# A change to a kernel

A Trainium2 kernel in raw Bass. Each change is traced through the code before it is run; then its result is given, and at the end why.

## The inputs

From the reference program:

~~~python
D_MODEL = 1024
BATCH = 1
SEQ = 256
DEPTH = 1
DEC_BATCH = 8
DEC_SEQ = 1
PAST_LEN = 2048
PAGE_SIZE = 128
SSD_HEADS = 16
SSD_HEADDIM = 64
SSD_D = SSD_HEADS * SSD_HEADDIM
SSD_GROUPS = 2
D_STATE = 128
CONV_W = 4
CONV_DIM = SSD_D + 2 * SSD_GROUPS * D_STATE
SSD_CHUNK = 64
HG_HEADS = 8
HG_DK = 128
HG_DV = 128
HG_D = HG_HEADS * HG_DV
HG_CHUNK = 32
D_MIX = SSD_D + HG_D
IN_SPLITS = (SSD_D, CONV_DIM, SSD_HEADS, HG_HEADS * HG_DK, HG_HEADS * HG_DK, HG_D, HG_D)
IN_COLS = sum(IN_SPLITS)
N_EGROUPS = 4
EXPERTS_PER_GROUP = 4
N_EXPERTS = N_EGROUPS * EXPERTS_PER_GROUP
EXPERT_FF = 512
TOP_K = 2
PLE_DIM = 256
EPS = 1e-6
kernel_name = 'hybrid_ssd_hgrn2_hmoe_decode_step'
~~~

The reference program's inputs, by name, type and shape:

~~~text
x_prompt: float32 [1, 256, 1024]
x_sample: float32 [8, 1, 1024]
state_ssm: float32 [1, 8, 16, 64, 128]
state_conv: float32 [1, 8, 3, 1536]
state_hgrn: float32 [1, 8, 8, 128, 128]
p_prompt: float32 [1, 1, 256, 256]
p_sample: float32 [1, 8, 1, 256]
norm_mix_w: float32 [1, 1024]
w_in: float32 [1, 1024, 6672]
conv_w: float32 [1, 4, 1536]
conv_b: float32 [1, 1536]
dt_bias: float32 [1, 16]
a_log: float32 [1, 16]
d_skip: float32 [1, 16]
ssd_norm_w: float32 [1, 1024]
lb_logits: float32 [2, 1024]
hg_norm_w: float32 [1, 1024]
w_out: float32 [1, 2048, 1024]
norm_ffn_w: float32 [1, 1024]
w_router_group: float32 [1, 1024, 4]
b_router_group: float32 [1, 4]
w_router_expert: float32 [1, 1024, 16]
b_router_expert: float32 [1, 4, 4]
w_exp_gate: float32 [1, 16, 1024, 512]
w_exp_up: float32 [1, 16, 1024, 512]
w_exp_down: float32 [1, 16, 512, 1024]
norm_ple_w: float32 [1, 1024]
w_ple_gate: float32 [1, 1024, 1024]
w_ple_proj: float32 [1, 256, 1024]
final_norm_w: float32 [1024]
~~~

## The kernel

This version passes the check below. Parts that the changes do not touch are left out, as marked.

~~~python
from contextlib import ExitStack
import concourse.bass as bass
import numpy as np
from concourse import mybir
ALU = mybir.AluOpType
ACT = mybir.ActivationFunctionType
AX = mybir.AxisListType
F32 = mybir.dt.float32
P = 128
D = 1024
NP_, NS = 256, 8
T = NP_ + NS
KT = D // P
H, HD, N = 16, 64, 128
G = 2
SD = H * HD
CONV = SD + 2 * G * N
# ... lines 18 to 26 stand in the diff
P_X, P_Q, P_F, P_V, P_G, P_Z = 0, 12, 20, 28, 36, 44
# ... lines 28 to 34 stand in the diff
    i = np.arange(P)
    row, col = i[:, None], i[None, :]
    c = np.zeros((P, K_N), np.float32)
    c[:, K_ID:K_ID + P] = row == col
    c[:, K_CAUSAL:K_CAUSAL + P] = row <= col
    c[:, K_ONES:K_ONES + P] = 1.0
    c[:, K_ONES + P:K_ONES + 2 * P] = row <= col
    c[:, K_AFTER:K_AFTER + P] = row > col
    for a in range(LEVELS):
        x = row ^ col
# ... lines 45 to 50 stand in the diff
        self.at = {}
    def add(self, *name):
# ... lines 53 to 60 stand in the diff
        a.add("xT", ft)
    v.add("prm")
    v.add("prmD")
# ... lines 64 to 68 left out
    for tt in range(2):
        for half in range(2):
# ... lines 71 to 85 left out
    for tt in range(2):
        for half in range(2):
            a.add("vtok", tt, half)
    for half in range(2):
        a.add("vs", half)
    for h in range(HH):
        for tt in range(2):
# ... lines 93 to 98 left out
    v.add("os")
# ... lines 100 to 102 left out
        v.add("on", h)
    for c in range(KT):
# ... lines 105 to 121 stand in the diff
    for i in range(2):
        a.add("pT", i)
# ... lines 124 to 127 left out
    for tt in range(3):
        for half in range(2):
            a.add("out", tt, half)
    return a, v
def build(nc, ins, outs, consts):
    ja, jv = make_jobs()
    ds = bass.ds
    def dram(name, shape):
# ... lines 136 to 141 stand in the diff
    w_pp = ins["w_ple_proj"][0].rearrange("(k p) c -> p k c", p=P)
    ctx = ExitStack()
    with ctx:
        def sb(name, shape):
            return ctx.enter_context(nc.sbuf_tensor(name, shape, F32))
        def sem(name):
            return ctx.enter_context(nc.semaphore(name))
        K = sb("K", [P, K_N])
        ident = K[:, K_ID:K_ID + P]
        ones = K[:, K_ONES:K_ONES + P]
        xT = sb("xT", [P, KT, T])
        hT = sb("hT", [P, KT, T])
        sq = sb("sq", [P, KT, T])
        prm = sb("prm", [P, R_N + 8])
        rstd = sb("rstd", [P, 2, T])
        arena = sb("arena", [P, ARENA])
        used = [0]
        def carve(*shape, at=None):
            if at is not None:
                used[0] = at
            n = int(np.prod(shape))
            v = arena[:, used[0]:used[0] + n]
            used[0] += n
            assert used[0] <= ARENA, used[0]
            if len(shape) == 1:
                return v
            names = "abcd"[:len(shape)]
            return v.rearrange(f"p ({' '.join(names)}) -> p {' '.join(names)}",
# ... lines 170 to 179 stand in the diff
        CBm = carve(G, 384)
        AM = carve(2, H, P)
# ... lines 182 to 198 left out
        KL = carve(2, NP_)
# ... lines 200 to 202 left out
        stage_h = carve(HH, DV)
        S2 = carve(2, HH, DV)
# ... lines 205 to 222 stand in the diff
        def small(*shape):
            n = int(np.prod(shape))
            v = smalls[:, sm[0]:sm[0] + n]
            sm[0] += n
            assert sm[0] <= 900
# ... lines 228 to 252 left out
        lbe = small(3, HH)
        dpair = small(2)
# ... lines 255 to 263 stand in the diff
        a_full, a_took = sem("a_full"), sem("a_took")
        v_full, v_took = sem("v_full"), sem("v_took")
        ld_k = sem("ld_k")
        ld_x = sem("ld_x")
        ld_p = sem("ld_p")
        ld_s = sem("ld_s")
        ld_r = sem("ld_r")
        w_slot = [sem("w_slot0"), sem("w_slot1")]
        sq_done, sd_done, norm_done = sem("sq_done"), sem("sd_done"), sem("norm_done")
        dve = sem("dve")
        ea_ready = sem("ea_ready")
        conv_done = sem("conv_done")
        silu_done = sem("silu_done")
        sp = sem("softplus")
        dt_ready = sem("dt_ready")
# ... lines 279 to 285 left out
        xds_ready = sem("xds_ready")
        u1_ready, u1_used = sem("u1_ready"), sem("u1_used")
# ... lines 288 to 293 stand in the diff
        vs_out, vb_in = sem("vs_out"), [sem("vb_in0"), sem("vb_in1")]
        s2_in = [sem("s2_in0"), sem("s2_in1")]
        s2_new, s2_out = sem("s2_new"), [sem("s2_out0"), sem("s2_out1")]
        s2_pe = sem("s2_pe")
        u2_ready = sem("u2_ready")
# ... lines 299 to 308 stand in the diff
        @block.sync
        def _(eng):
            eng.dma_start(K[:, :], consts).then_inc(ld_k, 16)
            for i, (t0, n) in enumerate(TOK):
                src = ins["x_prompt"][0, t0:t0 + n] if i < 2 else ins["x_sample"][:, 0]
                eng.dma_start(xtok[0:n, i], src).then_inc(ld_x, 16)
            def w_group(slot, group, col, after):
                if after is not None:
                    eng.wait_ge(a_full, after)
                eng.dma_start(W[:, slot].rearrange("p (k c) -> p k c", k=KT),
                              w_in[:, :, col]).then_inc(w_slot[slot], 16)
# ... lines 320 to 326 left out
            for g in range(2):
                w_group((11 + g) % 2, None, slice(C_Z + 512 * g, C_Z + 512 * g + 512),
                        PROJ0 + 4 * (10 + g))
            for g in range(4):
                if g < 2:
                    eng.wait_ge(a_full, PROJ0 + 4 * (12 + g))
                else:
# ... lines 334 to 359 stand in the diff
                eng.dma_start(dst, ostage[0:n, tt]).then_inc(o_store, 16)
            eng.wait_ge(o_store, 48)
        @block.gpsimd
        def _(eng):
            for r, name, rows in ((R_CW, "conv_w", 48), (R_CB, "conv_b", 12), (R_SN, "ssd_norm_w", 8),
# ... lines 365 to 369 left out
                eng.dma_start(prow[r:r + rows], src).then_inc(ld_p, 16)
            eng.dma_start(prow[R_FIN:R_FIN + 8], ins["final_norm_w"].rearrange("(c p) -> c p", p=P)).then_inc(ld_p, 16)
            eng.dma_start(prow[R_LB:R_LB + 16], ins["lb_logits"].rearrange("r (c p) -> (r c) p", p=P)).then_inc(ld_p, 16)
            eng.dma_start(dpair[0:KT], ins["d_skip"][0].rearrange("(f h) -> f h", h=2)).then_inc(ld_p, 16)
            eng.dma_start(crow[0:24], ins["state_conv"][0].rearrange("b k c -> (b k) c")).then_inc(ld_p, 16)
            eng.dma_start(wdt, w_in[:, :, C_DT:C_DT + H]).then_inc(ld_s, 16)
            eng.dma_start(dtb, ins["dt_bias"][0:1].to_broadcast([P, H])).then_inc(ld_s, 16)
            eng.dma_start(alog, ins["a_log"][0:1].to_broadcast([P, H])).then_inc(ld_s, 16)
            eng.dma_start(wr[:, :, 0:4], ins["w_router_group"][0].rearrange("(k p) c -> p k c", p=P)).then_inc(ld_r, 16)
            eng.dma_start(wr[:, :, 4:20], ins["w_router_expert"][0].rearrange("(k p) c -> p k c", p=P)).then_inc(ld_r, 16)
            eng.dma_start(rb[:, 0:4], ins["b_router_group"][0:1].to_broadcast([P, 4])).then_inc(ld_r, 16)
            eng.dma_start(rb[:, 4:20], ins["b_router_expert"][0:1].rearrange("o g e -> o (g e)").to_broadcast([P, E])
                          ).then_inc(ld_r, 16)
            eng.dma_start(outs[6][0, :, 0:2], ins["state_conv"][0, :, 1:3]).then_inc(store, 16)
            n_store = 1
            eng.wait_ge(v_took, jv["bcs"] + 1)
# ... lines 386 to 414 left out
            eng.wait_ge(a_took, ja["vs", 1] + 1)
# ... lines 416 to 420 left out
            eng.wait_ge(v_took, jv["y", KT - 1] + 1)
            for b in range(NS):
# ... lines 423 to 427 left out
                eng.dma_start(vb[:, s], v_rows[b:b + 1].to_broadcast([P, HH * DV])).then_inc(vb_in[s], 16)
                eng.dma_start(S2[:, s], ins["state_hgrn"][0, b].rearrange("h k v -> k h v")).then_inc(s2_in[s], 16)
# ... lines 430 to 436 left out
            eng.wait_ge(a_took, ja["sth", HH - 1] + 1)
            eng.dma_start(outs[4][0, 0].rearrange("h k v -> k h v"), stage_h).then_inc(store, 16)
            n_store += 1
# ... lines 440 to 445 stand in the diff
            def bank_a(n):
                if not isinstance(n, int) or n >= 4:
                    eng.wait_ge(a_took, n - 3)
            def open_a(*name):
                n = ja[name]
                bank_a(n)
                return bank[n % 4]
            def open_v(*name):
                n = jv[name]
                if n >= 4:
                    eng.wait_ge(v_took, n - 3)
                return bank[4 + n % 4]
            def norm(k):
# ... lines 459 to 462 left out
                last.then_inc(v_full, 1)
            eng.wait_ge(ld_k, 16)
            eng.wait_ge(ld_x, 48)
            for ft in range(KT):
# ... lines 467 to 469 left out
                last.then_inc(a_full, 1)
# ... lines 471 to 630 left out
            for g in range(G):
# ... lines 632 to 635 left out
                last.then_inc(v_full, 1)
            for h in range(HH):
                ps = open_v("on", h)
                eng.wait_ge(sq_m, 2)
                mm(ps[:, 0:T], ones, sq16[:, h], start=True, stop=True).then_inc(v_full, 1)
            eng.wait_ge(mixed, 16)
            for c in range(KT):
# ... lines 643 to 651 left out
                last.then_inc(v_full, 1)
# ... lines 653 to 655 left out
            ps = open_v("rt")
            for i, (t0, n) in enumerate(TOK):
# ... lines 658 to 713 stand in the diff
                    last = nc.tensor.transpose(ps[:, t0:t0 + n], ptok[0:n, i, c * P:(c + 1) * P], ident[0:n, 0:n])
# ... lines 715 to 722 stand in the diff
                    last = mm(ps[:, 0:T], w[:, k, (c % 4) * P:(c % 4 + 1) * P], hT[:, k], start=(k == 0), stop=(k == KT - 1))
                last.then_inc(a_full, 1)
                ps = open_v("pp", c)
                eng.wait_ge(a_took, ja["pT", 1] + 1)
                for k in range(2):
                    last = mm(ps[:, 0:T], wpp[:, k, c * P:(c + 1) * P], pT[:, k], start=(k == 0), stop=(k == 1))
                last.then_inc(v_full, 1)
            norm(3)
            eng.wait_ge(norm_done, 4 * KT)
            for i, (t0, n) in enumerate(TOK):
                for half in range(2):
# ... lines 734 to 736 left out
                    last.then_inc(a_full, 1)
        @block.scalar
        def _(eng):
            activation = nc.scalar.activation
            def full(*name):
                n = ja[name]
                eng.wait_ge(a_full, n + 1)
                return bank[n % 4]
            def norm(k):
                eng.wait_ge(norm_in[k][0], norm_in[k][1])
                activation(sq[:, :, :], xT[:, :, :], ACT.Square).then_inc(sq_done, 1)
# ... lines 748 to 808 left out
            def hg_head(h):
                hl = h % 2
                activation(PR[:, P_F + h, 0:NP_], full("o", h)[:, 0:NP_], ACT.Copy).then_inc(a_took, 1)
                activation(klt[:, hl].rearrange("p a b -> p (a b)"), full("klt", h)[:, 0:NP_], ACT.Copy).then_inc(a_took, 1)
                activation(stage_h[:, h], full("sth", h)[:, 0:DV], ACT.Copy).then_inc(a_took, 1)
# ... lines 814 to 816 left out
            for b in range(NS):
                eng.wait_ge(vb_in[b % 2], 16 * (b // 2 + 1))
                for h in range(HH):
# ... lines 820 to 822 left out
                    activation(U2[:, u % 2], vb[:, b % 2, h * DV:(h + 1) * DV], ACT.Copy,
                               scale=KK[:, h, NP_ + b:NP_ + b + 1]).then_inc(u2_ready, 1)
            zg = [PR[:, P_Z:P_Z + 8], PR[:, P_G:P_G + 8]]
            for z in zg:
                activation(z, z, ACT.Silu).then_inc(gate_silu, 1)
            eng.wait_ge(y_raw, 1)
            activation(sq16, PR[:, 0:8], ACT.Square).then_inc(sq_m, 1)
            eng.wait_ge(v_took, jv["yn", 1] + 1)
            activation(ms8[:, 2:4], ms8[:, 0:2], ACT.Sqrt).then_inc(sd_m, 1)
            eng.wait_ge(v_took, jv["os"] + 1)
            activation(sq16, PR[:, P_F:P_F + 8], ACT.Square).then_inc(sq_m, 1)
# ... lines 834 to 858 stand in the diff
            for c in range(KT):
                if c >= 2:
                    eng.wait_ge(v_took, jv["pp", c - 2] + 1)
                activation(gs[:, c % 2], full("pg", c)[:, 0:T], ACT.Sigmoid).then_inc(a_took, 1)
            norm(3)
            for i, (t0, n) in enumerate(TOK):
                for half in range(2):
                    activation(ostage[0:n, i, 512 * half:512 * half + 512], full("out", i, half)[0:n, :],
                               ACT.Copy).then_inc(a_took, 1)
        @block.vector
        def _(eng):
            own = [0]
            def link(ins_):
                own[0] += 1
                ins_.then_inc(dve, 1)
                eng.wait_ge(dve, own[0])
            def full(*name):
                n = jv[name]
                eng.wait_ge(v_full, n + 1)
                return bank[4 + n % 4]
            def took(*name):
                eng.wait_ge(v_took, jv[name] + 1)
            def tt(out, a, b, op=ALU.mult):
                return nc.vector.tensor_tensor(out, a, b, op)
            def ts(out, a, s1, op0, s2=None, op1=None):
                if op1 is None:
                    return nc.vector.tensor_scalar(out, a, s1, None, op0)
                return nc.vector.tensor_scalar(out, a, s1, s2, op0, op1)
            def stt(out, a, s, b, op0, op1):
                return nc.vector.scalar_tensor_tensor(out, a, s, b, op0, op1)
            def col(r):
                return prm[:, r:r + 1]
            def spread(x, n):
                rows = x.shape[0]
                return x.rearrange("p (h o) -> p h o", o=1).to_broadcast([rows, x.shape[1], n])
            def norm(k, row):
                ps = full("norm", k)
                ts(rstd[:, 0], ps[:, 0:T], 1.0 / D, ALU.mult, EPS, ALU.add).then_inc(v_took, 1)
                eng.wait_ge(sd_done, k + 1)
                link(nc.vector.reciprocal(rstd[:, 0], rstd[:, 1]))
                for ft in range(KT):
                    stt(hT[:, ft], xT[:, ft], col(row + ft), rstd[:, 0], ALU.mult, ALU.mult).then_inc(norm_done, 1)
# ... lines 901 to 1066 left out
            for g in range(G):
                ts(ms8[:, g], full("yn", g)[:, 0:T], 1.0 / (SD // G), ALU.mult, EPS, ALU.add).then_inc(v_took, 1)
            eng.wait_ge(sd_m, 1)
            link(nc.vector.reciprocal(ms8[:, 2:4], ms8[:, 2:4]))
            for f in range(KT):
                stt(y[:, f], y[:, f], col(R_SN + f), ms8[:, 2 + f // 4], ALU.mult, ALU.mult).then_inc(mixed, 1)
            eng.wait_ge(mixed, KT)
            for h in range(HH):
                ts(ms8[:, h], full("on", h)[:, 0:T], 1.0 / DV, ALU.mult, EPS, ALU.add).then_inc(v_took, 1)
# ... lines 1076 to 1078 left out
            for h in range(HH):
                stt(o[:, h], o[:, h], col(R_HN + h), ms8[:, h], ALU.mult, ALU.mult).then_inc(mixed, 1)
            for c in range(KT):
                tt(xT[:, c], xT[:, c], full("mix", c)[:, 0:T], ALU.add).then_inc(v_took, 1)
            norm(1, R_FFN)
            def bc(x, n=4):
                return x.rearrange("p (t o) -> p t o", o=1).to_broadcast([P, 3, n])
            def red(out, x, op):
                link(nc.vector.tensor_reduce(out, x, AX.X, op))
            def first_max(out, x, tmp, m):
                red(m, x, ALU.max)
                link(tt(tmp, x, bc(m), ALU.is_equal))
                link(tt(tmp, tmp, w4))
                red(m, tmp, ALU.max)
# ... lines 1093 to 1099 stand in the diff
            took("rt")
            lg = rt[:, :, 0:4]
            red(r1[:, 0], lg, ALU.max)
            tt(rs[:, 0], lg, bc(r1[:, 0]), ALU.subtract).then_inc(r_in, 1)
            link(tt(rs[:, 3], lg, rb[:, 0:4].rearrange("p (o e) -> p o e", o=1).to_broadcast([P, 3, 4]), ALU.add))
# ... lines 1105 to 1113 left out
            ohb = ohg.rearrange("p t (g o) -> p t g o", o=1).to_broadcast([P, 3, EG, EPG])
# ... lines 1115 to 1119 left out
            tt(rs[:, 8], rs[:, 7], bc(r1[:, 6]), ALU.subtract).then_inc(r_in, 1)
# ... lines 1121 to 1128 left out
            link(tt(rs[:, 10], rs[:, 9], bc(r1[:, 0])))
            link(tt(rs[:, 10], rs[:, 10], rs[:, 16]))
            red(r1[:, 1], rs[:, 10], ALU.add)
            link(nc.vector.reciprocal(r1[:, 2], r1[:, 1]))
# ... lines 1133 to 1157 stand in the diff
            for c in range(KT):
                ps = full("pp", c)
                eng.wait_ge(a_took, ja["pg", c] + 1)
                link(tt(gs[:, c % 2], gs[:, c % 2], ps[:, 0:T]))
# ... lines 1162 to 1169 left out
def kernel(**inputs):
# ... lines 1171 to 1173 left out
    arrays, ins = {}, {}
    for name in _INS:
        x = np.ascontiguousarray(inputs[name])
        arrays[f"in_{name}"] = x
        ins[name] = nc.dram_tensor(f"in_{name}", x.shape, mybir.dt.from_np(x.dtype), kind="ExternalInput").ap()
# ... lines 1179 to 1184 left out
~~~

## The check

Each version is built for the chip and then run in the instruction-level simulator with its race detector on. The run must end, and the outputs must be finite and agree with the reference within bounds. A version can fail by a data race, a semaphore race, a deadlock, NaN or inf, wrong values, a read of memory that it has not written, or a refusal by the build. The simulator fills memory that was never written with NaN and refuses most reads of bytes that still belong to an earlier tile.

## Change 1, to the kernel above

~~~diff
--- before.py
+++ after.py
@@ -18,9 +18,11 @@
 CT = CONV // P
 HH, DK, DV = 8, 128, 128
 E, EG, EPG, FF = 16, 4, 4, 512
+TOP_K = 2
+FAR = 1e6
 PLE = 256
 EPS = 1e-6
-ARENA = 43500
+ARENA = 43400
 TOK = [(0, 128), (128, 128), (256, 8)]
 BIG = 1e30
 C_Z, C_X, C_DT, C_Q = 0, SD, SD + CONV, SD + CONV + H
@@ -28,7 +30,9 @@
 NPROJ = 52
 LEVELS = 7
 K_ID, K_CAUSAL, K_ONES, K_AFTER, K_LM, K_W4 = 0, 128, 256, 512, 640, 640 + 1024
-K_N = K_W4 + 4
+K_IOTA = K_W4 + 4
+K_TOK = K_IOTA + 384
+K_N = K_TOK + 3
 R_CW, R_CB, R_SN, R_HN, R_MIX, R_FFN, R_PLE, R_FIN, R_LB = 0, 48, 60, 68, 76, 84, 92, 100, 108
 R_N = 124
 def constants():
@@ -45,6 +49,8 @@
         c[:, K_LM + a * P:K_LM + (a + 1) * P] = (x >= 2 ** a) & (x < 2 ** (a + 1)) & (row < col)
     c[:, K_LM + LEVELS * P:K_LM + (LEVELS + 1) * P] = row == col
     c[:, K_W4:K_W4 + 4] = [4, 3, 2, 1]
+    c[:, K_IOTA:K_IOTA + 3 * P] = np.arange(1, 3 * P + 1)
+    c[:, K_TOK:K_TOK + 3] = row + P * np.arange(3)
     return c
 class JobList:
     def __init__(self):
@@ -53,8 +59,13 @@
         self.at[name] = len(self.at)
     def __getitem__(self, name):
         return self.at[name if isinstance(name, tuple) else (name,)]
-def n0(name):
-    return slice(name[1] % 4, name[1] % 4 + 1)
+class ExpertSems:
+    def __init__(self, sem, k):
+        for name in ("g", "u", "x", "t", "d"):
+            setattr(self, name + "_full", sem(f"{k}_{name}_full"))
+            setattr(self, name + "_took", sem(f"{k}_{name}_took"))
+        for name in ("wg", "wu", "wd", "rows", "sent"):
+            setattr(self, name, [sem(f"{k}_{name}{i}") for i in range(2)])
 def make_jobs():
     a, v = JobList(), JobList()
     for ft in range(KT):
@@ -105,17 +116,11 @@
         v.add("mix", c)
     v.add("norm", 1)
     v.add("rt")
-    while len(v.at) % 4:
-        v.add("skip", len(v.at))
-    while len(a.at) % 4:
-        a.add("skip", len(a.at))
-    for e in range(E):
-        for b in range(3):
-            a.add("gate", e, b)
-            a.add("actT", e, b)
-            v.add("up", e, b)
-            v.add("down", e, b, 0)
-            v.add("down", e, b, 1)
+    for tt in range(3):
+        for half in range(2):
+            a.add("ht", tt, half)
+    v.add("cnt")
+    v.add("tab")
     for ft in range(KT):
         v.add("yt", ft)
     v.add("norm", 2)
@@ -136,6 +141,8 @@
         return nc.dram_tensor(name, shape, F32, kind="Internal").ap()
     bc_rows = dram("bc_rows", (NS, 2 * G * N))
     v_rows = dram("v_rows", (NS, HH * DV))
+    h_rows = dram("h_rows", (T, D))
+    pair_rows = dram("pair_rows", (TOP_K * T, D))
     w_in = ins["w_in"][0].rearrange("(k p) c -> p k c", p=P)
     w_out = ins["w_out"][0].rearrange("(k p) c -> p k c", p=P)
     w_pg = ins["w_ple_gate"][0].rearrange("(k p) c -> p k c", p=P)
@@ -170,10 +177,12 @@
                                **{c: s for c, s in zip(names, shape)})
         PR = carve(NPROJ, T)
         W = carve(2, 4096)
+        smalls = carve(900)
+        early = used[0]
         CV = carve(CT, T)
         vtok = carve(2, D)
-        smalls = carve(900)
         temp = used[0]
+        slot0 = early + 2 * KT * T
         xdt = carve(2, D)
         xw = carve(2, D)
         btok = carve(2, G * N)
@@ -205,18 +214,31 @@
         vb = carve(2, HH * DV)
         U2 = carve(2, DV)
         junk = rstd[:, 0, 0:N]
-        sq16 = carve(KT, T, at=temp)
+        KK = sq
+        sq16 = carve(KT, T, at=early)
         ms8 = carve(KT, T)
-        KK = sq
-        EW = carve(2, 3, 4096, at=0)
-        acc = carve(3, D)
+        assert used[0] <= slot0
+        htok = carve(3, D, at=early)
+        EW = [carve(3, 4096, at=slot0), carve(3, 4096, at=0)]
+        xg = carve(2, D)
+        xgT = carve(2, KT, P)
         sil = carve(2, FF)
         act = carve(2, FF)
         actT = carve(2, 4, P)
-        WP = carve(2, 4096, at=0)
+        ys = carve(2, D)
+        assert used[0] <= early
+        OH = carve(2, 3, P, at=slot0 + 12288)
+        rv = carve(3, E, 4)
+        tabf = carve(3 * E, 4)
+        Mt = carve(3, E)
+        slot1 = carve(3, E)
+        pairs = carve(3, 2, D, at=0)
+        acc = carve(3, D)
+        WP = carve(2, 4096, at=slot0)
+        wpp = carve(2, D)
         ptok = carve(3, PLE)
-        pT = carve(2, T)
-        wpp = carve(2, D)
+        assert used[0] <= slot0 + 12288
+        pT = carve(2, T, at=12288)
         gs = carve(2, T)
         ostage = carve(3, D)
         sm = [0]
@@ -255,9 +277,12 @@
         wr = sb("wr", [P, KT, 20])
         rb = sb("rb", [P, 20])
         rt = sb("rt", [P, 3, 20])
-        rs = sb("rs", [P, 24, 3, 4])
+        rs = sb("rs", [P, 18, 3, 4])
         gates = sb("gates", [P, 3, E])
         r1 = sb("r1", [P, 8, 3])
+        chips = sb("chips", [P, 2])
+        row_of = ctx.enter_context(nc.sbuf_tensor("rows", [P, 2, 3 * E], mybir.dt.uint32))
+        most = ctx.enter_context(nc.sbuf_tensor("most", [P, 1], mybir.dt.int32))
         dtx = sq[0:NS, 0:4, :].rearrange("p a b -> p (a b)")[:, 0:D]
         eax = sq[0:NS, 4:8, :].rearrange("p a b -> p (a b)")[:, 0:D]
         bank = [ctx.enter_context(nc.psum_tensor(f"bank{i}", [P, 512], F32)) for i in range(8)]
@@ -288,6 +313,7 @@
         store = sem("store")
         hg_sig, hg_fk = sem("hg_sig"), sem("hg_fk")
         drow_ready = sem("drow_ready")
+        mixers_done = sem("mixers_done")
         lb_exp, lb_in = sem("lb_exp"), sem("lb_in")
         qk_ready, kl_ready = sem("qk_ready"), sem("kl_ready")
         at_ready = sem("at_ready")
@@ -299,10 +325,14 @@
         y_raw, gate_silu, sq_m, sd_m, mixed = (sem("y_raw"), sem("gate_silu"), sem("sq_m"), sem("sd_m"),
                                                sem("mixed"))
         r_in, r_exp = sem("r_in"), sem("r_exp")
-        e_slot = [sem("e_slot0"), sem("e_slot1")]
-        acc_clear = sem("acc_clear")
+        hrow_out = sem("hrow_out")
+        mt_ready, oh_ready, oh_used, tab_ready = sem("mt_ready"), sem("oh_ready"), sem("oh_used"), sem("tab_ready")
+        xg_clear = sem("xg_clear")
+        pair_in, acc_ready = sem("pair_in"), sem("acc_ready")
+        main, over = ExpertSems(sem, "m"), ExpertSems(sem, "o")
+        o_tab, o_tab_took, o_oh_ready, o_oh_used = sem("o_tab"), sem("o_tab_took"), sem("o_oh_ready"), sem("o_oh_used")
+        wp_again = sem("wp_again")
         ld_pp = sem("ld_pp")
-        wp_slot = [sem("wp_slot0"), sem("wp_slot1")]
         o_store = sem("o_store")
         block = ctx.enter_context(nc.Block())
         PROJ0 = ja["proj", 0]
@@ -334,26 +364,57 @@
                     eng.wait_ge(v_full, jv["mix", 2 * (g - 2) + 1] + 1)
                 eng.dma_start(W[:, (13 + g) % 2].rearrange("p (k c) -> p k c", k=16),
                               w_out[:, :, 256 * g:256 * g + 256]).then_inc(w_slot[(13 + g) % 2], 16)
-            eng.wait_ge(v_took, jv["mix", KT - 1] + 1)
-            with eng.Fori(0, 4) as it:
-                for j in range(4):
-                    s = j % 2
-                    ex = it * 4 + j
-                    eng.wait_ge(v_full, it * 36 + (jv["up", 0, 0] + 9 * (j - 1) if j else jv["up", 0, 0] - 9))
-                    for m, name in enumerate(("w_exp_gate", "w_exp_up")):
-                        eng.dma_start(EW[:, s, m].rearrange("p (k c) -> p k c", k=KT),
-                                      ins[name][0, ds(ex, 1)].rearrange("e (k p) c -> p (e k) c", p=P)
-                                      ).then_inc(e_slot[s], 16)
-                    eng.dma_start(EW[:, s, 2].rearrange("p (k c) -> p k c", k=4),
-                                  ins["w_exp_down"][0, ds(ex, 1)].rearrange("e (k p) c -> p (e k) c", p=P)
-                                  ).then_inc(e_slot[s], 16)
-            eng.wait_ge(v_took, jv["down", E - 1, 2, 1] + 1)
-            eng.dma_start(ptok[:, 0:2], ins["p_prompt"][0, 0].rearrange("(t p) c -> p t c", p=P)).then_inc(ld_pp, 16)
-            eng.dma_start(ptok[0:NS, 2], ins["p_sample"][0, :, 0]).then_inc(ld_pp, 16)
-            eng.dma_start(wpp[:, :], w_pp).then_inc(ld_pp, 16)
-            for g in range(2):
-                eng.dma_start(WP[:, g].rearrange("p (k c) -> p k c", k=KT),
-                              w_pg[:, :, 512 * g:512 * g + 512]).then_inc(wp_slot[g], 16)
+            def weights(m, t, ex, h, p, first):
+                for k, (name, slot, full, used_by) in enumerate((
+                        ("w_exp_gate", m.wg, m.g_full, t - 1), ("w_exp_up", m.wu, m.u_full, t - 1),
+                        ("w_exp_down", m.wd, m.d_full, t * 2 - 2))):
+                    if not first:
+                        eng.wait_ge(full, used_by)
+                    eng.dma_start(EW[p][:, k].rearrange("p (k c) -> p k c", k=KT if k < 2 else 4),
+                                  ins[name][0, ds(ex, 1)].rearrange("e (k p) c -> p (e k) c", p=P)
+                                  ).then_inc(slot[p], 16)
+            def ple_weights(done):
+                eng.dma_start(ptok[:, 0:2], ins["p_prompt"][0, 0].rearrange("(t p) c -> p t c", p=P)).then_inc(done, 16)
+                eng.dma_start(ptok[0:NS, 2], ins["p_sample"][0, :, 0]).then_inc(done, 16)
+                eng.dma_start(wpp[:, :], w_pp).then_inc(done, 16)
+                for g in range(2):
+                    eng.dma_start(WP[:, g].rearrange("p (k c) -> p k c", k=KT),
+                                  w_pg[:, :, 512 * g:512 * g + 512]).then_inc(done, 16)
+            eng.wait_ge(v_full, jv["os"] + 1)
+            eng.wait_ge(a_took, ja["sth", HH - 1] + 1)
+            eng.wait_ge(mixers_done, 1)
+            weights(main, 0, 0, 0, 0, True)
+            eng.wait_ge(v_full, jv["mix", KT - 1] + 1)
+            weights(main, 1, 1, 0, 1, True)
+            with eng.Fori(1, E // 2) as it:
+                for p in range(2):
+                    weights(main, it * 2 + p, it * 2 + p, it, p, False)
+            eng.wait_ge(main.d_full, 2 * (E - 1))
+            ple_weights(ld_pp)
+            eng.wait_ge(tab_ready, 1)
+            crowded = eng.value_load(most[0:1, 0:1], min_val=0, max_val=T)
+            with eng.If(crowded > P):
+                eng.wait_ge(main.d_full, 2 * E)
+                eng.wait_ge(ld_pp, 80)
+                for t in range(2):
+                    weights(over, t, t, 0, t, True)
+                with eng.Fori(1, E // 2) as it:
+                    for p in range(2):
+                        weights(over, it * 2 + p, it * 2 + p, it, p, False)
+                with eng.Fori(E // 2, E) as it:
+                    for p in range(2):
+                        weights(over, it * 2 + p, it * 2 + (p - E), it, p, False)
+                eng.wait_ge(over.d_full, 4 * E)
+                ple_weights(wp_again)
+                for p in range(2):
+                    eng.wait_ge(over.sent[p], 16 * E)
+            eng.wait_ge(main.d_full, 2 * E)
+            for p in range(2):
+                eng.wait_ge(main.sent[p], 16 * (E // 2))
+            for k in range(TOP_K):
+                r = pair_rows[k * T:(k + 1) * T]
+                eng.dma_start(pairs[:, 0:2, k], r[0:NP_].rearrange("(t p) d -> p t d", p=P)).then_inc(pair_in, 16)
+                eng.dma_start(pairs[0:NS, 2, k], r[NP_:T]).then_inc(pair_in, 16)
             for tt, (t0, n) in enumerate(TOK):
                 eng.wait_ge(a_took, ja["out", tt, 1] + 1)
                 dst = outs[0][0, t0:t0 + n] if tt < 2 else outs[1][:, 0]
@@ -440,6 +501,46 @@
             eng.wait_ge(store, 16 * n_store)
             eng.wait_ge(s2_out[0], 16 * 4)
             eng.wait_ge(s2_out[1], 16 * 4)
+            eng.memset(chips[:, 0:1], 0.0).then_inc(mixers_done, 1)
+            eng.wait_ge(v_full, jv["mix", KT - 1] + 1)
+            for p in range(2):
+                eng.memset(xg[:, p], 0.0).then_inc(xg_clear, 1)
+            def gather(m, t, base):
+                p = t % 2
+                if t >= 2:
+                    eng.wait_ge(m.x_full, 2 * (t - 2) + 2)
+                eng.indirect_dma_start(
+                    out=xg[:, p], out_offset=None, in_=h_rows,
+                    in_offset=bass.IndirectOffsetOnAxis(ap=row_of[:, 0, base + t:base + t + 1], axis=0),
+                    bounds_check=T - 1, oob_is_err=False).then_inc(m.rows[p], 16)
+            def scatter(m, t, base):
+                p = t % 2
+                eng.wait_ge(m.d_took, 2 * (t + 1))
+                eng.indirect_dma_start(
+                    out=pair_rows, out_offset=bass.IndirectOffsetOnAxis(ap=row_of[:, 1, base + t:base + t + 1], axis=0),
+                    in_=ys[:, p], in_offset=None,
+                    bounds_check=TOP_K * T - 1, oob_is_err=False).then_inc(m.sent[p], 16)
+            def tokens(m, n, base):
+                for t in range(2):
+                    gather(m, t, base)
+                for t in range(n):
+                    if t + 2 < n:
+                        gather(m, t + 2, base)
+                    scatter(m, t, base)
+            eng.wait_ge(tab_ready, 1)
+            eng.wait_ge(hrow_out, 48)
+            eng.wait_ge(xg_clear, 2)
+            tokens(main, E, 0)
+            crowded = eng.value_load(most[0:1, 0:1], min_val=0, max_val=T)
+            with eng.If(crowded > P):
+                eng.wait_ge(o_tab_took, 1)
+                for p in range(2):
+                    eng.wait_ge(main.sent[p], 16 * (E // 2))
+                tokens(over, 2 * E, E)
+                for p in range(2):
+                    eng.wait_ge(over.sent[p], 16 * E)
+            for p in range(2):
+                eng.wait_ge(main.sent[p], 16 * (E // 2))
         @block.tensor
         def _(eng):
             mm = nc.tensor.matmul
@@ -658,56 +759,121 @@
                 for k in range(KT):
                     last = mm(ps[0:n, 20 * i:20 * i + 20], hT[:, k, t0:t0 + n], wr[:, k], start=(k == 0), stop=(k == KT - 1))
             last.then_inc(v_full, 1)
-            for name in jv.at:
-                if name[0] == "skip":
-                    mm(open_v(*name)[:, 0:1], ident, ones[:, 0:1], start=True, stop=True).then_inc(v_full, 1)
-            for name in ja.at:
-                if name[0] == "skip":
-                    mm(open_a(*name)[:, 0:1], ident, ones[:, 0:1], start=True, stop=True).then_inc(a_full, 1)
-            A0, V0 = ja["gate", 0, 0], jv["up", 0, 0]
-            assert A0 % 4 == 0 and V0 % 4 == 0
-            with eng.Fori(0, 4) as it:
-                for j in range(4):
-                    s = j % 2
-                    wg = EW[:, s, 0].rearrange("p (k c) -> p k c", k=KT)
-                    wu = EW[:, s, 1].rearrange("p (k c) -> p k c", k=KT)
-                    wd = EW[:, s, 2].rearrange("p (k c) -> p k c", k=4)
-                    eng.wait_ge(e_slot[s], it * 96 + 48 * (j // 2 + 1))
-                    for b, (t0, n) in enumerate(TOK):
-                        u = 3 * j + b
-                        na, nv = 2 * u, 3 * u
-                        eng.wait_ge(a_took, it * 24 + (A0 + na - 3))
-                        ps = bank[na % 4]
-                        for k in range(KT):
-                            last = mm(ps[0:n, :], hT[:, k, t0:t0 + n], wg[:, k], start=(k == 0), stop=(k == KT - 1))
-                        last.then_inc(a_full, 1)
-                        eng.wait_ge(v_took, it * 36 + (V0 + nv - 3))
-                        ps = bank[4 + nv % 4]
-                        for k in range(KT):
-                            last = mm(ps[0:n, :], hT[:, k, t0:t0 + n], wu[:, k], start=(k == 0), stop=(k == KT - 1))
-                        last.then_inc(v_full, 1)
-                        eng.wait_ge(a_took, it * 24 + (A0 + na - 2))
-                        eng.wait_ge(v_took, it * 36 + (V0 + nv + 1))
-                        ps = bank[(na + 1) % 4]
-                        for k in range(4):
-                            last = nc.tensor.transpose(ps[:, k * P:(k + 1) * P], act[:, u % 2, k * P:(k + 1) * P], ident)
-                        last.then_inc(a_full, 1)
-                        eng.wait_ge(a_took, it * 24 + (A0 + na + 2))
-                        for half in range(2):
-                            eng.wait_ge(v_took, it * 36 + (V0 + nv + 1 + half - 3))
-                            ps = bank[4 + (nv + 1 + half) % 4]
-                            for k in range(4):
-                                last = mm(ps[0:n, :], actT[:, u % 2, k, 0:n], wd[:, k, 512 * half:512 * half + 512],
-                                          start=(k == 0), stop=(k == 3))
-                            last.then_inc(v_full, 1)
+            for i, (t0, n) in enumerate(TOK):
+                for half in range(2):
+                    ps = open_a("ht", i, half)
+                    for j in range(4):
+                        last = nc.tensor.transpose(ps[0:n, j * P:(j + 1) * P], hT[:, 4 * half + j, t0:t0 + n], ident)
+                    last.then_inc(a_full, 1)
+            eng.wait_ge(mt_ready, 3)
+            ps = open_v("cnt")
+            for i in range(4):
+                c = slice(E * i, E * i + E)
+                for k in range(min(i + 1, 3)):
+                    last = mm(ps[:, c], ones if k < i else K[:, K_CAUSAL:K_CAUSAL + P], Mt[:, k],
+                              start=(k == 0), stop=(k == min(i, 2)))
+            last.then_inc(v_full, 1)
+            def table(ps, turns, ready, used_, done):
+                for t in range(turns):
+                    eng.wait_ge(ready, t + 1)
+                    for i in range(3):
+                        last = mm(ps[:, 4 * t:4 * t + 4], OH[:, t % 2, i], rv[:, i, t % E], start=(i == 0), stop=(i == 2))
+                    last.then_inc(used_ if t < turns - 1 else done, 1)
+            table(open_v("tab"), E, oh_ready, oh_used, v_full)
+            def gate(m, t, h, p, wait=True):
+                wg = EW[p][:, 0].rearrange("p (k c) -> p k c", k=KT)
+                eng.wait_ge(m.x_took, t * 2 + 2)
+                if wait:
+                    eng.wait_ge(m.t_took, t - 1)
+                eng.wait_ge(m.wg[p], h * 16 + 16)
+                for k in range(KT):
+                    last = mm(bank[p][:, :], xgT[:, p, k], wg[:, k], start=(k == 0), stop=(k == KT - 1))
+                last.then_inc(m.g_full, 1)
+            def turn_rows(m, t, h, p):
+                eng.wait_ge(m.rows[p], h * 16 + 16)
+                for half in range(2):
+                    for j in range(4):
+                        c = slice((4 * half + j) * P, (4 * half + j + 1) * P)
+                        last = nc.tensor.transpose(bank[2 + half][:, j * P:(j + 1) * P], xg[:, p, c], ident)
+                    last.then_inc(m.x_full, 1)
+            def up(m, t, h, p, wait=True):
+                wu = EW[p][:, 1].rearrange("p (k c) -> p k c", k=KT)
+                if wait:
+                    eng.wait_ge(m.u_took, t - 1)
+                eng.wait_ge(m.wu[p], h * 16 + 16)
+                for k in range(KT):
+                    last = mm(bank[4 + p][:, :], xgT[:, p, k], wu[:, k], start=(k == 0), stop=(k == KT - 1))
+                last.then_inc(m.u_full, 1)
+            def down(m, t, h, p, wait=True):
+                wd = EW[p][:, 2].rearrange("p (k c) -> p k c", k=4)
+                eng.wait_ge(m.t_took, t + 1)
+                eng.wait_ge(m.wd[p], h * 16 + 16)
+                for half in range(2):
+                    if wait:
+                        eng.wait_ge(m.d_took, t * 2 - 1 + half)
+                    for k in range(4):
+                        last = mm(bank[6 + half][:, :], actT[:, p, k], wd[:, k, 512 * half:512 * half + 512],
+                                  start=(k == 0), stop=(k == 3))
+                    last.then_inc(m.d_full, 1)
+            def turn_act(m, t, h, p):
+                eng.wait_ge(m.u_took, t + 1)
+                for k in range(4):
+                    last = nc.tensor.transpose(bank[p][:, k * P:(k + 1) * P], act[:, p, k * P:(k + 1) * P], ident)
+                last.then_inc(m.t_full, 1)
+            def experts(m, n):
+                turn_rows(m, 0, 0, 0)
+                gate(m, 0, 0, 0, wait=False)
+                turn_rows(m, 1, 0, 1)
+                up(m, 0, 0, 0, wait=False)
+                turn_act(m, 0, 0, 0)
+                gate(m, 1, 0, 1, wait=False)
+                turn_rows(m, 2, 1, 0)
+                up(m, 1, 0, 1, wait=False)
+                down(m, 0, 0, 0, wait=False)
+                turn_act(m, 1, 0, 1)
+                with eng.Fori(1, n // 2 - 1) as it:
+                    t = it * 2
+                    gate(m, t, it, 0)
+                    turn_rows(m, t + 1, it, 1)
+                    up(m, t, it, 0)
+                    down(m, t - 1, it - 1, 1)
+                    turn_act(m, t, it, 0)
+                    gate(m, t + 1, it, 1)
+                    turn_rows(m, t + 2, it + 1, 0)
+                    up(m, t + 1, it, 1)
+                    down(m, t, it, 0)
+                    turn_act(m, t + 1, it, 1)
+                t, h = n - 2, n // 2 - 1
+                gate(m, t, h, 0)
+                turn_rows(m, t + 1, h, 1)
+                up(m, t, h, 0)
+                down(m, t - 1, h - 1, 1)
+                turn_act(m, t, h, 0)
+                gate(m, t + 1, h, 1)
+                up(m, t + 1, h, 1)
+                down(m, t, h, 0)
+                turn_act(m, t + 1, h, 1)
+                down(m, t + 1, h, 1)
+                eng.wait_ge(m.d_took, 2 * n)
+                eng.wait_ge(m.t_took, n)
+            eng.wait_ge(a_took, ja["ht", 2, 1] + 1)
+            eng.wait_ge(v_took, jv["tab"] + 1)
+            experts(main, E)
+            eng.wait_ge(tab_ready, 1)
+            crowded = eng.value_load(most[0:1, 0:1], min_val=0, max_val=T)
+            with eng.If(crowded > P):
+                table(bank[4], 2 * E, o_oh_ready, o_oh_used, o_tab)
+                eng.wait_ge(o_tab_took, 1)
+                experts(over, 2 * E)
+                eng.wait_ge(wp_again, 80)
             for ft in range(KT):
                 ps = open_v("yt", ft)
-                eng.wait_ge(v_took, jv["down", E - 1, 2, 1] + 1)
+                eng.wait_ge(acc_ready, 3)
                 for i, (t0, n) in enumerate(TOK):
                     last = nc.tensor.transpose(ps[:, t0:t0 + n], acc[0:n, i, ft * P:(ft + 1) * P], ident[0:n, 0:n])
                 last.then_inc(v_full, 1)
             norm(2)
-            eng.wait_ge(ld_pp, 48)
+            eng.wait_ge(ld_pp, 80)
             for c in range(2):
                 ps = open_a("pT", c)
                 for i, (t0, n) in enumerate(TOK):
@@ -715,8 +881,6 @@
                 last.then_inc(a_full, 1)
             eng.wait_ge(norm_done, 3 * KT)
             for c in range(KT):
-                if c % 4 == 0:
-                    eng.wait_ge(wp_slot[c // 4], 16)
                 w = WP[:, c // 4].rearrange("p (k c) -> p k c", k=KT)
                 ps = open_a("pg", c)
                 for k in range(KT):
@@ -834,25 +998,52 @@
             eng.wait_ge(v_took, jv["on", HH - 1] + 1)
             activation(ms8[:, :], ms8[:, :], ACT.Sqrt).then_inc(sd_m, 1)
             norm(1)
+            def turned_rows(m, t, p):
+                for half in range(2):
+                    eng.wait_ge(m.x_full, t * 2 + (half + 1))
+                    activation(xgT[:, p, 4 * half:4 * half + 4].rearrange("p k c -> p (k c)"), bank[2 + half][:, :],
+                               ACT.Copy).then_inc(m.x_took, 1)
+            def silu(m, t, p, wait=True):
+                eng.wait_ge(m.g_full, t + 1)
+                if wait:
+                    eng.wait_ge(m.u_took, t - 1)
+                activation(sil[:, p], bank[p][:, :], ACT.Silu).then_inc(m.g_took, 1)
+            def turned_act(m, t, p):
+                eng.wait_ge(m.t_full, t + 1)
+                activation(actT[:, p].rearrange("p k c -> p (k c)"), bank[p][:, :], ACT.Copy).then_inc(m.t_took, 1)
+            def experts(m, n):
+                turned_rows(m, 0, 0)
+                for t in range(2):
+                    silu(m, t, t, wait=False)
+                    turned_rows(m, t + 1, 1 - t)
+                    turned_act(m, t, t)
+                with eng.Fori(1, n // 2 - 1) as it:
+                    for p in range(2):
+                        t = it * 2 + p
+                        silu(m, t, p)
+                        turned_rows(m, t + 1, 1 - p)
+                        turned_act(m, t, p)
+                silu(m, n - 2, 0)
+                turned_rows(m, n - 1, 1)
+                turned_act(m, n - 2, 0)
+                silu(m, n - 1, 1)
+                turned_act(m, n - 1, 1)
+            for i, (t0, n) in enumerate(TOK):
+                for half in range(2):
+                    activation(htok[0:n, i, 512 * half:512 * half + 512], full("ht", i, half)[0:n, :],
+                               ACT.Copy).then_inc(a_took, 1)
+                eng.wait_ge(a_took, ja["ht", i, 1] + 1)
+                eng.dma_start(h_rows[t0:t0 + n], htok[0:n, i]).then_inc(hrow_out, 16)
             eng.wait_ge(r_in, 1)
             activation(rs[:, 1], rs[:, 0], ACT.Exp).then_inc(r_exp, 1)
             eng.wait_ge(r_in, 2)
             activation(rs[:, 9], rs[:, 8], ACT.Exp).then_inc(r_exp, 1)
-            for name in ja.at:
-                if name[0] == "skip":
-                    activation(rstd[:, 1, n0(name)], full(*name)[:, 0:1], ACT.Copy).then_inc(a_took, 1)
-            A0, V0 = ja["gate", 0, 0], jv["up", 0, 0]
-            with eng.Fori(0, 4) as it:
-                for j in range(4):
-                    for b, (t0, n) in enumerate(TOK):
-                        u = 3 * j + b
-                        na = 2 * u
-                        eng.wait_ge(a_full, it * 24 + (A0 + na + 1))
-                        eng.wait_ge(v_took, it * 36 + (V0 + 3 * u - 5))
-                        activation(sil[0:n, u % 2], bank[na % 4][0:n, :], ACT.Silu).then_inc(a_took, 1)
-                        eng.wait_ge(a_full, it * 24 + (A0 + na + 2))
-                        activation(actT[:, u % 2, :, 0:n], bank[(na + 1) % 4][:, :].rearrange("p (k c) -> p k c", k=4)[:, :, 0:n],
-                                   ACT.Copy).then_inc(a_took, 1)
+            experts(main, E)
+            eng.wait_ge(tab_ready, 1)
+            crowded = eng.value_load(most[0:1, 0:1], min_val=0, max_val=T)
+            with eng.If(crowded > P):
+                experts(over, 2 * E)
+            eng.wait_ge(hrow_out, 48)
             norm(2)
             for c in range(2):
                 activation(pT[:, c], full("pT", c)[:, 0:T], ACT.Copy).then_inc(a_took, 1)
@@ -1093,7 +1284,9 @@
                 link(tt(out, tmp, bc(m), ALU.is_equal))
             w4 = K[:, K_W4:K_W4 + 4].rearrange("p (o e) -> p o e", o=1).to_broadcast([P, 3, 4])
             link(nc.vector.memset(rt[:, :, :], 0.0))
-            link(nc.vector.memset(acc[:, :, :], 0.0))
+            eng.wait_ge(mixers_done, 1)
+            for i in range(3):
+                link(nc.vector.memset(Mt[:, i], 0.0))
             ps = full("rt")
             link(nc.vector.tensor_copy(rt[:, 0:2], ps[:, 0:40].rearrange("p (t c) -> p t c", c=20)))
             nc.vector.tensor_copy(rt[0:NS, 2], ps[0:NS, 40:60]).then_inc(v_took, 1)
@@ -1133,25 +1326,84 @@
             link(tt(r1[:, 2], r1[:, 2], r1[:, 5]))
             link(tt(rs[:, 10], rs[:, 10], bc(r1[:, 2])))
             link(tt(g4, ohb, rs[:, 10].rearrange("p t (o e) -> p t o e", o=1).to_broadcast([P, 3, EG, EPG])))
-            for name in jv.at:
-                if name[0] == "skip":
-                    nc.vector.tensor_copy(rstd[:, 0, n0(name)], full(*name)[:, 0:1]).then_inc(v_took, 1)
-            A0, V0 = ja["gate", 0, 0], jv["up", 0, 0]
-            with eng.Fori(0, 4) as it:
-                for j in range(4):
-                    ex = it * 4 + j
-                    for b, (t0, n) in enumerate(TOK):
-                        u = 3 * j + b
-                        na, nv = 2 * u, 3 * u
-                        eng.wait_ge(v_full, it * 36 + (V0 + nv + 1))
-                        eng.wait_ge(a_took, it * 24 + (A0 + na + 1))
-                        stt(act[0:n, u % 2], sil[0:n, u % 2], gates[0:n, b, ds(ex, 1)], bank[4 + nv % 4][0:n, :],
-                            ALU.mult, ALU.mult).then_inc(v_took, 1)
-                        for half in range(2):
-                            eng.wait_ge(v_full, it * 36 + (V0 + nv + half + 2))
-                            c = acc[0:n, b, 512 * half:512 * half + 512]
-                            tt(c, c, bank[4 + (nv + half + 1) % 4][0:n, :], ALU.add).then_inc(v_took, 1)
-            took("down", E - 1, 2, 1)
+            chosen = rs[:, 16].rearrange("p t (o e) -> p t o e", o=1).to_broadcast([P, 3, EG, EPG])
+            for i, (t0, n) in enumerate(TOK):
+                tt(Mt[0:n, i].rearrange("p (g e) -> p g e", g=EG), ohb[0:n, i], chosen[0:n, i]).then_inc(mt_ready, 1)
+            tokid = K[:, K_TOK:K_TOK + 3]
+            nc.vector.tensor_copy(rv[:, :, :, 0], spread(tokid, E))
+            link(nc.vector.tensor_copy(rv[:, :, :, 1], gates[:, :, :]))
+            nc.vector.memset(rv[:, :, :, 3], 1.0)
+            link(stt(rs[:, 17], rs[:, 15], float(T), bc(tokid), ALU.mult, ALU.add))
+            link(nc.vector.tensor_copy(rv[:, :, :, 2].rearrange("p t (g e) -> p t g e", g=EG),
+                                       rs[:, 17].rearrange("p t (o e) -> p t o e", o=1).to_broadcast([P, 3, EG, EPG])))
+            ps = full("cnt")
+            eng.wait_ge(mt_ready, 3)
+            tt(slot1[:, :, :], ps[:, 0:3 * E].rearrange("p (t e) -> p t e", e=E), Mt[:, :, :])
+            nc.vector.tensor_reduce(most[:, :], ps[:, 3 * E:4 * E], AX.X, ALU.max).then_inc(v_took, 1)
+            took("cnt")
+            def one_hots(turns, first, ready, used_):
+                for t in range(turns):
+                    c = (first + t) // E
+                    if t >= 2:
+                        eng.wait_ge(used_, t - 1)
+                    tt(OH[:, t % 2], K[:, K_IOTA + P * c:K_IOTA + P * c + P].rearrange("p (o s) -> p o s", o=1)
+                       .to_broadcast([P, 3, P]),
+                       slot1[:, :, t % E:t % E + 1].to_broadcast([P, 3, P]), ALU.is_equal).then_inc(ready, 1)
+            def tables(ps, turns, first, took_):
+                f = tabf[:, first:first + turns]
+                nc.vector.tensor_copy(f.rearrange("p t c -> p (t c)"), ps[:, 0:4 * turns]).then_inc(took_, 1)
+                return f
+            def row_numbers(f, turns, first):
+                link(ts(f[:, :, 3], f[:, :, 3], -FAR, ALU.mult, FAR, ALU.add))
+                link(tt(row_of[:, 0, first:first + turns], f[:, :, 0], f[:, :, 3], ALU.add))
+                return tt(row_of[:, 1, first:first + turns], f[:, :, 2], f[:, :, 3], ALU.add)
+            one_hots(E, 0, oh_ready, oh_used)
+            f = tables(full("tab"), E, 0, v_took)
+            took("tab")
+            row_numbers(f, E, 0).then_inc(tab_ready, 1)
+            eng.wait_ge(tab_ready, 1)
+            def mul(m, t, p, base):
+                eng.wait_ge(m.u_full, t + 1)
+                eng.wait_ge(m.g_took, t + 1)
+                stt(act[:, p], sil[:, p], tabf[:, ds(t + base, 1), 1], bank[4 + p][:, :], ALU.mult, ALU.mult
+                    ).then_inc(m.u_took, 1)
+            def result(m, t, h, p, wait=True):
+                for half in range(2):
+                    eng.wait_ge(m.d_full, t * 2 + (1 + half))
+                    if wait and not half:
+                        eng.wait_ge(m.sent[p], h * 16)
+                    nc.vector.tensor_copy(ys[:, p, 512 * half:512 * half + 512], bank[6 + half][:, :]).then_inc(m.d_took, 1)
+            def experts(m, n, base):
+                mul(m, 0, 0, base)
+                mul(m, 1, 1, base)
+                result(m, 0, 0, 0, wait=False)
+                mul(m, 2, 0, base)
+                result(m, 1, 0, 1, wait=False)
+                mul(m, 3, 1, base)
+                result(m, 2, 1, 0)
+                with eng.Fori(2, n // 2) as it:
+                    t = it * 2
+                    mul(m, t, 0, base)
+                    result(m, t - 1, it - 1, 1)
+                    mul(m, t + 1, 1, base)
+                    result(m, t, it, 0)
+                result(m, n - 1, n // 2 - 1, 1)
+            experts(main, E, 0)
+            crowded = eng.value_load(most[0:1, 0:1], min_val=0, max_val=T)
+            with eng.If(crowded > P):
+                one_hots(2 * E, E, o_oh_ready, o_oh_used)
+                eng.wait_ge(o_tab, 1)
+                f = tables(bank[4], 2 * E, E, dve)
+                own[0] += 1
+                eng.wait_ge(dve, own[0])
+                row_numbers(f, 2 * E, E).then_inc(o_tab_took, 1)
+                eng.wait_ge(o_tab_took, 1)
+                for p in range(2):
+                    eng.wait_ge(main.sent[p], 16 * (E // 2))
+                experts(over, 2 * E, E)
+            eng.wait_ge(pair_in, 64)
+            for i, (t0, n) in enumerate(TOK):
+                tt(acc[0:n, i], pairs[0:n, i, 0], pairs[0:n, i, 1], ALU.add).then_inc(acc_ready, 1)
             for ft in range(KT):
                 tt(xT[:, ft], xT[:, ft], full("yt", ft)[:, 0:T], ALU.add).then_inc(v_took, 1)
             norm(2, R_PLE)
~~~

### Trace

1. Hunks in order.
 - Constants: K gains K_IOTA (384 columns) and K_TOK (3). ARENA becomes 43400.
 - ExpertSems: ten x_full/x_took style semaphores plus five pairs, built twice.
 - Jobs: skip, gate, actT, up and down go; `ht` (6), `cnt` and `tab` come in.
 - DRAM: h_rows and pair_rows.
 - Arena: smalls move before CV; sq16/ms8 move to `early`; EW, xg, xgT, ys, OH, rv, tabf, Mt, slot1, pairs, WP and pT are placed anew.
 - Small tensors: rs 24 to 18; chips, rows and most are added.
 - Sync: weights per matrix, PLE weights, an If, pair loads.
 - Gpsimd: xg memset, indirect gathers and scatters, an If.
 - PE: h transposes, counts, tables, pipelined experts, an If.
 - Scalar: row turning, silu, htok store, an If.
 - Vector: Mt, rv, slot1, one-hots, row numbers, experts, an If, pair sum.

2. Do the arena addresses collide? PR is 0..13728, W ends at 21920, smalls at 22820 = early, CV at 25988, vtok at 28036 = temp. slot0 = 22820 + 4224 = 27044. sq16 and ms8 end exactly at 27044, and htok ends at 25892. EW[0] is 27044..39332, EW[1] 0..12288, xg to 14336, xgT to 16384, sil to 17408, act to 18432, actT to 19456, ys to 21504, which is at most 22820. OH to slot1 span 39332..40580. WP, wpp and ptok end at 38052. All asserts hold.

3. Does SBUF still fit? Visible words: K 2055, xT/hT/sq 6336, prm 132, rstd 528, arena 43400, wr 160, rb 20, rt 60, rs 216, gates 48, r1 24, chips/rows/most 99. The sum is 53078 words = 212312 B, against about 208 KiB. Some declarations are left out, so about 500 B is an upper figure for the slack. No printed line exceeds the limit.

4. Who still uses the overwritten bytes? EW[0] waits `v_full` os, `a_took` sth and `mixers_done`, which gpsimd raises after its store and s2_out waits. EW[1] waits `v_full` for the last mix, after which PE has read y and o. The xg memset has the same wait. htok is written after PE ran the ht transposes, which stand behind the router matmuls on the norm-1 result and so behind the ms8 reads. The readers of CV in left-out lines cannot be inspected; sq16 waits y_raw.

5. Are the counts right? For i=0..2, full `ones` blocks for k<i plus the causal block give inclusive ranks. For i=3, k runs 0..2 with ones, a total. Groups in the bank run one after another, so a `first_mm` clear (PSUM page of the Trainium skill) costs no open group. Unselected tokens give slot1 = 0, while iota starts at 1. Mt is zeroed first, so rows 8..127 of block 2 are written.

6. Are the tables and indices sound? An empty slot has f3=0, hence row 1e6, out of bounds and skipped; its gate is 0. xg was memset, so skipped rows stay finite. For over, first=16 gives iota blocks 1 and 2, tabf 16..47 and row_of 16..47. Experts for turns 16..31 come from `it * 2 + (p - E)`, i.e. 0..15.

7. PE against scalar and vector, main, n=16.
 - First: gate 0 waits x_took 2; turn_act 0 waits u_took 1; down 0 waits t_took 1.
 - Middle, t=6: gate waits t_took 5, so bank 0 was drained by turned_act 4; up waits u_took 5; down 5 waits d_took 10 then 11, exactly results up to (4, half 1) and (5, half 0) once half 0 is read. Each bank is free.
 - Last: the loop ends at t=13 having turned rows 14; the epilogue turns 15, and PE waits d_took 32 and t_took 16. Scalar's loop also ends at 13, vector's at 14 plus result 15.
 - xgT[p] for t+2 is written after turn_rows(t+2), which follows up(t) on PE.

8. Can gpsimd stall the ring? Gather t+2 is issued after scatter t-1, which needs d_took 2t. PE reaches turn_rows(t+2) after down(t-1), so it is satisfied. Result 2 waits sent[0] >= 16, i.e. scatter 0. Result 15 waits sent[1] >= 112, seven earlier scatters. No cycle here. rows[p] and each weight semaphore have one DMA in flight.

9. Weight reuse: expert t waits g_full t-1 and d_full 2t-2, so t-2 is finished. PLE weights wait d_full 30; EW[0] last served t=14. Pairs wait d_full 32 and all sent. Closed.

10. Do the If bodies keep every shared counter consistent on both paths? o_tab, o_oh and wp_again are waited on only inside. The vector body differs: `f = tables(bank[4], 2 * E, E, dve)` increments `dve`, followed by `own[0] += 1`, and `row_numbers` calls `link` twice. Each `link` does `own[0] += 1` in Python while `ins_.then_inc(dve, 1)` runs only if the branch is taken. So building the body adds 3 to own[0], whereas skipping it adds 0 to dve.

11. Following the skipped path: let own[0] be X before the If, and dve X too. After it own[0] is X+3. The pair sum uses acc_ready, and the yt adds use v_took. Then norm(2, R_PLE) reaches `link(nc.vector.reciprocal(rstd[:, 0], rstd[:, 1]))`: dve becomes X+1, and `eng.wait_ge(dve, own[0])` wants X+4. Nobody else increments dve in the printed lines, and vector itself is blocked. norm_done never reaches 24, so PE halts, `pg` never arrives, and sync waits for `out` for ever.

12. Is the branch skipped? The condition is `crowded > P`, i.e. an expert with more than 128 of 264 tokens. There are 528 pairs over 16 experts, 33 on average; about 66 tokens choose each group on average, and an expert's count cannot exceed its group's. Exceeding 128 needs about half the tokens in one group. The drawn router values are not printed, so this is likely rather than proven. With the branch taken the two counts agree.

13. Weighing: the layout, pipeline and DMA waits close. The surviving fault is the `dve` count, three short whenever no expert is crowded, and the next `link` then never returns. The forecast is a hang in norm 2 on vector; the remaining doubt is strongly skewed routing and the left-out declarations in the SBUF sum.

Verdict before the run: it deadlocks (chance of passing: 14 in 100).

### Result

The version deadlocked.

~~~text
DeadlockException: Deadlock detected!
simulate(): machine quiescent with 15 timeline(s) still parked — deadlock:
  Core 0: DVE waits for an instruction of its own.
  The program has branches, so an instruction said to be still to come may never run.
  Core 0: DVE is stuck at I-5745 (TensorScalarPtr, kernel.py:1079): dve (Sem114) is 213 and must be >= 216. DVE I-5755 (TensorTensor, ke
~~~

## Trying a fix

Steps 10 and 11 found it: dve (Sem114) is 213 against 216, the three increments of the skipped body; stuck I-5745 is likely norm 2's first `stt`. The text is cut at I-5755. The branch needs its own semaphore and count; padding the other path would be more fragile.

~~~diff
--- before.py
+++ after.py
@@ -333,4 +333,5 @@
         o_tab, o_tab_took, o_oh_ready, o_oh_used = sem("o_tab"), sem("o_tab_took"), sem("o_oh_ready"), sem("o_oh_used")
         wp_again = sem("wp_again")
+        o_dve = sem("o_dve")
         ld_pp = sem("ld_pp")
         o_store = sem("o_store")
@@ -1060,8 +1061,8 @@
         def _(eng):
             own = [0]
-            def link(ins_):
-                own[0] += 1
-                ins_.then_inc(dve, 1)
-                eng.wait_ge(dve, own[0])
+            def link(ins_, done=dve, count=own):
+                count[0] += 1
+                ins_.then_inc(done, 1)
+                eng.wait_ge(done, count[0])
             def full(*name):
                 n = jv[name]
@@ -1354,7 +1355,7 @@
                 nc.vector.tensor_copy(f.rearrange("p t c -> p (t c)"), ps[:, 0:4 * turns]).then_inc(took_, 1)
                 return f
-            def row_numbers(f, turns, first):
-                link(ts(f[:, :, 3], f[:, :, 3], -FAR, ALU.mult, FAR, ALU.add))
-                link(tt(row_of[:, 0, first:first + turns], f[:, :, 0], f[:, :, 3], ALU.add))
+            def row_numbers(f, turns, first, done=dve, count=own):
+                link(ts(f[:, :, 3], f[:, :, 3], -FAR, ALU.mult, FAR, ALU.add), done, count)
+                link(tt(row_of[:, 0, first:first + turns], f[:, :, 0], f[:, :, 3], ALU.add), done, count)
                 return tt(row_of[:, 1, first:first + turns], f[:, :, 2], f[:, :, 3], ALU.add)
             one_hots(E, 0, oh_ready, oh_used)
@@ -1394,8 +1395,7 @@
                 one_hots(2 * E, E, o_oh_ready, o_oh_used)
                 eng.wait_ge(o_tab, 1)
-                f = tables(bank[4], 2 * E, E, dve)
-                own[0] += 1
-                eng.wait_ge(dve, own[0])
-                row_numbers(f, 2 * E, E).then_inc(o_tab_took, 1)
+                f = tables(bank[4], 2 * E, E, o_dve)
+                eng.wait_ge(o_dve, 1)
+                row_numbers(f, 2 * E, E, o_dve, [1]).then_inc(o_tab_took, 1)
                 eng.wait_ge(o_tab_took, 1)
                 for p in range(2):
~~~

Both paths now leave `dve` and `own[0]` equal, so the reciprocal of norm 2 brings the count its next instruction awaits. Inside the branch, `o_dve` counts 1, 2, 3 from a fresh start. One more semaphore is needed, likely within the 256 on the core, of which some are reserved. The risk left is a fault hidden behind norm 2, in the reuse of arena bytes by `pT`, `gs`, `ostage` and `WP`, or a wrong value in the routed pairs; the printed waits cover those uses. Chance of passing: 86 in 100.

The patched version passed the check.

The run confirms that the path around the branch now ends with right values; that it fits the build's limits follows too. It does not run the `o_dve` links inside the branch, and the patched version was not run on a chip. The patch cures the fault and gives up only one more semaphore. The stuck instruction is indeed norm 2's first `stt`: the message's line 1079 is the `return` line of `stt`, and the vector lines from the branch to norm 2 are all printed, with no `link` before norm 2's reciprocal.

## Why change 1 failed

The rule comes from the code's arithmetic: a threshold fixed while the kernel is built must be reached by the increments that happen on whichever path leads to its wait. Before the change the vector code printed had no runtime branch, only a runtime loop whose body calls no `link`. A chip would hang too (not run): the Trainium skill's page on debugging hangs names unsatisfiable semaphore waits as a cause.

The trace in hindsight. The forecast was right, and steps 10 and 11 decided it. Step 7 has one false count: "down 5 waits d_took 10 then 11". The code's `t * 2 - 1 + half` gives 9 then 10, which is result 4's half 0 and half 1. The conclusion that the banks are free still holds. Step 12 held the skipped branch for likely; the gap of 3 settles it. Step 3 rested on left-out declarations; the build got through, so the space sufficed. Step 4 left the CV readers open, and the patched version's pass settles them only for the simulator.

To carry over. When a kernel gains a runtime branch, check every build-time counter that feeds a semaphore wait: if code inside the branch raises the counter, later waits outside it must still be reachable when the branch is skipped.
